# A change to a kernel

A Trainium2 kernel in Tile. Each change is traced through the code before it is run; then its result is given, and at the end why.

## The inputs

From the reference program:

~~~python
D_MODEL = 1024
BATCH = 1
SEQ = 1024
DEPTH = 1
CTX_LEN = 256
GRID_W = 64
CHUNK = 128
ROWS_PER_CHUNK = CHUNK // GRID_W
MIX_W = D_MODEL
S5_W = D_MODEL // 4
GM_W = MIX_W - S5_W
GM_HEAD_DIM = 128
GM_HEADS = GM_W // GM_HEAD_DIM
S5_GROUP = 16
S5_GROUPS = S5_W // S5_GROUP
S5_STATE = 64
IN_COLS = S5_W + 2 * GM_W
N_EXPERTS = 16
CAPACITY_FACTOR = 2
D_FF = 2816
ALPHA = (2.0 * DEPTH) ** 0.25
BETA = (8.0 * DEPTH) ** -0.25
LN_EPS = 1e-6
kernel_name = 'hybrid_gmlp_s5_ecmoe_prefix_dit_block'
_first_inputs = setup_inputs
_narrow_inputs = setup_inputs
~~~

The reference program's inputs, by name, type and shape:

~~~text
x: float32 [1, 1024, 1024]
c: float32 [1, 1024]
ctx: float32 [1, 256, 1024]
c_ctx: float32 [1024]
w_ada: float32 [1, 1024, 6144]
b_ada: float32 [1, 6144]
w_in: float32 [1, 1024, 1792]
gm_ws: float32 [1, 6, 128, 128]
gm_bs: float32 [1, 6, 128]
s5_a_re: float32 [1, 2, 16, 64]
s5_a_im: float32 [1, 2, 16, 64]
s5_log_step: float32 [1, 2, 16]
s5_b_re: float32 [1, 2, 16, 64, 16]
s5_b_im: float32 [1, 2, 16, 64, 16]
s5_c_re: float32 [1, 2, 16, 16, 64]
s5_c_im: float32 [1, 2, 16, 16, 64]
s5_d: float32 [1, 16, 16]
s5_w_glu: float32 [1, 256, 256]
s5_b_glu: float32 [1, 256]
w_out: float32 [1, 1024, 1024]
ln1_g: float32 [1, 1024]
ln1_b: float32 [1, 1024]
w_router: float32 [1, 1024, 16]
moe_w_gate: float32 [1, 16, 1024, 2816]
moe_w_up: float32 [1, 16, 1024, 2816]
moe_w_down: float32 [1, 16, 2816, 1024]
ln2_g: float32 [1, 1024]
ln2_b: float32 [1, 1024]
~~~

## The kernel

This version passes the check below. Parts that the changes do not touch are left out, as marked.

~~~python
import collections
import itertools
import math
from contextlib import ExitStack
import concourse.bass as bass
import concourse.tile as tile
from concourse import mybir
from concourse._compat import with_exitstack
F32 = mybir.dt.float32
F32R = mybir.dt.float32r
BF = mybir.dt.bfloat16
I32 = mybir.dt.int32
AF = mybir.ActivationFunctionType
OP = mybir.AluOpType
PSUM = bass.MemoryType.PSUM
D = 1024
SEQ = 1024
NT = SEQ // 128
E = 16
DFF = 2816
ALPHA = 2.0 ** 0.25
LN_EPS = 1e-6
MAGIC = 12582912.0
PI = math.pi
PPE = 33
# ... lines 26 to 28 left out
AHEAD = 3
NH = 4
NR = 1
FREE = 0, 4, 0, 2, 0, 0, 1, 1
FREE2 = 1
LASTMM = (0, 0), (0, 1), (1, 0), (1, 1), (2, 0), (3, 0), (2, 1), (3, 1)
STEPS = 3
WAIT = 20
LATE = 519, 520
YAT = 7
YSUM = 4
FINAL = 525
BYDVE = 0, 1
SPREAD = 22
WHOLE = 0, 2, 4, 6, 10, 12, 16, 18, 525, 526, 527
SMALL = [("ident", 128), ("combo", 130), ("before", 128), ("cc", 16), ("b_ada", 48), ("gm_bs", 6), ("b_glu", 2),
         ("w_router", 128), ("dcol", 8), ("id2", 16), ("tidx", 8), ("pidx", 1), ("slots", 128)]
LAG = 1, 2, 3, 4
HOLD = 0
EARLY = 2
HDVE = (1,)
def bc(ap, shape):
    return ap.to_broadcast(shape)
class S5:
    def __init__(self, nc, pool, psum, psum_tr, ident, id2, dcol):
        self.nc, self.ps, self.ptr = nc, psum, psum_tr
        self.ident, self.id2, self.dcol = ident, id2, dcol
        self.half = [pool, pool]
    def more(self, pool):
        self.half[1] = pool
    def t(self, name, *shape, tag=None, q=0):
        return self.half[q % 2].tile([128, *shape], F32, name=name, tag=tag or name)
# ... lines 61 to 74 left out
    def cmul(self, o, a, b, t):
        v = self.nc.vector
        v.tensor_tensor(t[0], a[0], b[0], OP.mult)
        v.tensor_tensor(t[1], a[1], b[1], OP.mult)
        v.tensor_tensor(t[2], a[0], b[1], OP.mult)
        v.tensor_tensor(t[3], a[1], b[0], OP.mult)
        v.tensor_tensor(o[0], t[0], t[1], OP.subtract)
        v.tensor_tensor(o[1], t[2], t[3], OP.add)
    def powers(self, out, base, n, t, sq):
# ... lines 84 to 87 left out
        v.tensor_copy(out[1][:, :, 1:2], base[1])
        k, i, cur = 2, 0, base
        while k < n:
            nxt = (sq[0][:, :, i:i + 1], sq[1][:, :, i:i + 1])
            self.cmul(nxt, cur, cur, [x[:, :, 0:1] for x in t])
            m = min(k, n - k)
            self.cmul([o[:, :, k:k + m] for o in out], [o[:, :, 0:m] for o in out],
# ... lines 95 to 98 left out
    def flip(self, out, src, n, order):
        for c in range(2):
            o = out[c].rearrange("p (q d r) k -> p q d r k", q=4, d=2)
            s = src[c].rearrange("p (q d r) k -> p q d r k", q=4, d=2)
            for d in range(2):
                x = s[:, :, d, :, 0:n]
                self.nc.vector.tensor_copy(o[:, :, d], x if order[d] > 0 else x[:, :, :, ::-1])
    def load(self, src):
        self.par = self.t("par", 4, 160, tag="z0").rearrange("p a b -> p (a b)")
        self.nc.sync.dma_start(self.par[:, 0:560], src[:, 0:560])
    def load_c(self, src):
        self.pc = self.t("pc", 2, 256).rearrange("p a b -> p (a b)")
        self.nc.sync.dma_start(self.pc, src[:, 560:1072])
# ... lines 112 to 207 left out
    def tmps(self, *shape):
        n = math.prod(shape)
        x = [self.t(f"tmp{i}", 320)[:, 0:n] for i in range(2)]
        if len(shape) == 3:
            return [y.rearrange("p (a b c) -> p a b c", a=shape[0], b=shape[1]) for y in x]
        return [y.rearrange("p (a b) -> p a b", a=shape[0]) for y in x]
    def cmul2(self, o, a, b, conj=False):
        v = self.nc.vector
        for c in range(0, o[0].shape[1], 2):
# ... lines 217 to 227 left out
    def lift_b(self, q):
        c = slice(4 * q, 4 * q + 4)
        sh = [128, 4, 8, 16]
        self.bl = [self.t(f"bl{i}", 4, 8, 16, tag=f"bp{i}", q=q) for i in range(2)]
        yield from self.cmul2(self.bl, [bc(x[:, c, :, None], sh) for x in self.pb],
                              [bc(x[:, c, None, :], sh) for x in self.bb])
        for i in range(2):
            for gp in range(2):
                rows = slice(64 * gp, 64 * gp + 64)
                self.nc.vector.tensor_scalar(self.bz[i][rows, :, 16 * gp:16 * gp + 16], self.bb[i][rows, c],
                                             -1.0 if i else 1.0, None, op0=OP.mult)
    def turn_b(self):
        blT = [self.t(f"blT{i}", 4, 128) for i in range(2)]
        for i in range(2):
            ps = self.ptr()
            for k in range(4):
                self.nc.tensor.transpose(ps[:, k * 128:(k + 1) * 128], self.bl[i][:, k].rearrange("p j h -> p (j h)"),
                                         self.ident)
            self.nc.scalar.activation(blT[i].rearrange("p c x -> p (c x)"), ps, AF.Copy)
        return blT
    def lift_c(self, q):
        c = slice(4 * q, 4 * q + 4)
        sh = [128, 4, 9, 16]
        cri = [self.pc[:, 256 * i:256 * i + 256].rearrange("p (c h) -> p c h", h=16) for i in range(2)]
        self.cx = [self.t(f"cx{i}", 4, 9, 16, q=q) for i in range(2)]
        yield from self.cmul2(self.cx, [bc(x[:, c, :, None], sh) for x in self.pa],
                              [bc(x[:, c, None, :], sh) for x in cri])
    def phasors(self, q):
        c = slice(4 * q, 4 * q + 4)
        sh = [128, 4, 10, 16]
        e = [self.t(f"e{i}", 4, 160, q=q) for i in range(2)]
        yield from self.cmul2([x.rearrange("p c (a b) -> p c a b", a=10) for x in e],
                   [bc(x[:, c, :, None], sh) for x in self.ea], [bc(x[:, c, None, :], sh) for x in self.eb])
        return e
# ... lines 262 to 358 left out
def block_kernel(ctx: ExitStack, tc: tile.TileContext, a: dict, out: bass.AP):
    nc = tc.nc
    v, act, pe, pool = nc.vector, nc.scalar, nc.tensor, nc.gpsimd
    dram = ctx.enter_context(tc.tile_pool(name="dram", bufs=1, space=bass.MemoryType.DRAM))
    K = ctx.enter_context(tc.tile_pool(name="consts", bufs=1))
    S_ = ctx.enter_context(tc.tile_pool(name="slots", bufs=1))
    ctx.enter_context(tc.manual_schedule())
    pp = tc.tile_pool(name="psum", bufs=1, space=PSUM)
    banks = {"pool": pp.__enter__(), "mm": 2, "sp": 2, "tr": 2, "ac": 1, "rk": 1}
    def bank(name):
        return banks["pool"].tile([128, 512], F32, name=name, bufs=banks[name])
    def mm():
        return bank("mm")
    def trp():
        return bank("tr")
    def acp():
        return bank("ac")
    turn = itertools.cycle(("ac", "rk"))
    def acp2():
        return bank(next(turn))
    x_d = a["x"].rearrange("(t p) d -> t p d", p=128)
    mix_d = dram.tile([NT, 128, 768], F32, name="mix_d")
    n2_d = dram.tile([SEQ, D], F32, name="n2_d")
    tz_d = dram.tile([4, 32, 512], F32, name="tz_d")
    g_d = dram.tile([2, D], F32, name="g_d")
    acc_d = dram.tile([SEQ, D], F32, name="acc_d")
# ... lines 385 to 387 left out
    for h in range(1, 6):
        for i in range(2):
            if h < 4:
                ada_at[pair] = len(src)
                src += [a["w_ada"][8 + 2 * pair], a["w_ada"][9 + 2 * pair]]
                pair += 1
            if h < 5 and i == 0:
                w_at[h + 1] = len(src)
                src.append(a["w_in"][h + 2])
    wo_at = len(src)
    src += [a["w_out"][i] for i in (1, 2, 3, 0)]
    n_pre = len(src)
    seq = []
    for e in range(E):
        for n in range(6):
            g = 2 if n < 5 else 1
            b = e * PPE + n * 6
            seq += [(e, n, "g", j, b + j) for j in range(g)]
            seq += [(e, n, "u", j, b + g + j) for j in range(g)]
            if n:
                seq += [(e, n - 1, "d", j, b - 2 + j) for j in range(2)]
        seq += [(e, 5, "d", 0, e * PPE + 32)]
    queue = [("w", i) for i in range(len(seq))]
    late = [("l2", 0), ("last", 0)] + [("acc", i) for i in range(NT // 2)]
    for i, item in itertools.zip_longest(LATE, late):
        queue.insert(i or len(queue), item)
    queue = [("gate", i) for i in range(4)] + queue
    load_item = {"w": lambda t, i, eng: eng.dma_start(t, a["w_moe"][seq[i][4]]),
                 "gate": lambda t, i, eng: eng.dma_start(t, a["w_ada"][20 + i])}
    raw = {}
    state = {"next": 0}
    turns = dict.fromkeys(("big", "raw", "wh", "wl"), 0)
    free = collections.deque((S_, f"s{i}") for i in (8, 9, 10, 12))
    held = {}
    def slot(name, kind, shape, dtype=F32):
        first, n = {"big": (0, 8), "raw": (8, 2), "wh": (10, 2), "wl": (12, 2)}[kind]
        i = first + turns[kind] % n
        turns[kind] += 1
        return S_.tile(shape, dtype, name=name, tag=f"s{i}")
    def load_next(eng=nc.sync):
        i = state["next"]
        if i < n_pre:
            raw[i] = slot("raw", "big" if i < 8 else "raw", [128, 2048])
            nc.sync.dma_start(raw[i], src[i])
        elif i < n_pre + len(queue):
            item = queue[i - n_pre]
            held[item] = pl, tag = free.popleft()
            raw[item] = pl.tile([128, 2048], F32, name="raw", tag=tag)
            load_item[item[0]](raw[item], item[1], eng)
        state["next"] = i + 1
    def load_to(n, eng=nc.sync):
        while state["next"] < n_pre + n:
            load_next(eng)
    sp = K.tile([128, a["small"].shape[1]], F32, name="sp")
    nc.sync.dma_start(sp, a["small"])
    off = {}
    o = 0
# ... lines 445 to 447 left out
    ident, combo, before = off["ident"], off["combo"], off["before"]
    bcol = off["b_ada"].rearrange("p (c o) -> p c o", o=1)
    w_r = off["w_router"].rearrange("p (k e) -> p k e", e=E)
    mhalf = K.tile([128, 8], F32, name="mhalf")
    v.memset(mhalf, -0.5)
    def stats(x, st, mv, rstd, w=512):
        for i in range(x.shape[1] // w):
            v.bn_stats(st[:, i], x[:, i * w:(i + 1) * w])
        end_stats(st, mv, rstd)
    def end_stats(st, mv, rstd):
        v.bn_aggr(mv, st)
        pool.tensor_scalar(rstd, mv[:, 1:2], LN_EPS, None, op0=OP.add)
        pool.tensor_tensor(rstd, rstd, mhalf[:, 0:1], OP.pow)
    def open_pool(name, side=None):
        c = tc.tile_pool(name=name, bufs=1, side=side) if side else tc.tile_pool(name=name, bufs=1)
        return c, c.__enter__()
    def close(c):
        c.__exit__(None, None, None)
    def finish_stats(st):
        mv = K.tile([128, 2], F32, name="mv", bufs=3)
        rstd = K.tile([128, 1], F32, name="rstd", bufs=3)
        end_stats(st, mv, rstd)
        return mv, rstd
    def row_stats(x):
        st = K.tile([128, 2, 6], F32, name="st", bufs=3)
        for i in range(2):
            v.bn_stats(st[:, i], x[:, i * 512:(i + 1) * 512])
        return finish_stats(st)
# ... lines 476 to 484 left out
    NI = len(items)
    tok, turned, xm = {}, {}, {}
    def tok_load(i):
        if i >= NI:
            return
        kind, t = items[i]
        xt = X_.tile([128, D], F32, name="xt", bufs=3)
        nc.sync.dma_start(xt, x_d[t] if kind == "x" else a["ctx"][t * 128:(t + 1) * 128])
        tok[i] = [xt, None]
    def tok_stats(i):
        if i < NI:
            tok[i][1] = row_stats(tok[i][0])
    def tok_norm(i):
        if i < NI:
            xt, (mv, rstd) = tok[i]
            v.tensor_scalar(xt, xt, mv[:, 0:1], rstd, op0=OP.subtract, op1=OP.mult)
    def tok_turn(i):
        if i >= NI:
            return
        xt = tok.pop(i)[0]
        turned[i] = []
        for half in range(2):
            p = trp()
            for c in range(4):
                k = 4 * half + c
                pe.transpose(p[:, c * 128:(c + 1) * 128], xt[:, k * 128:(k + 1) * 128], ident)
            turned[i].append(p)
    def take(i):
        kind, t = items[i]
        s = slice(t % 2 * 128, t % 2 * 128 + 128)
        return [x[:, :, s] for x in xm[kind, t // 2]]
    def tok_mod(i):
# ... lines 517 to 523 left out
        for half, p in enumerate(turned.pop(i)):
            t = X_.tile([128, 4, 128], F32, name="xmt", bufs=2)
# ... lines 526 to 532 left out
    def ada_piece(i, p):
        t = raw.pop(i).rearrange("p (k n) -> p k n", k=8)
        for r in range(2):
            for c in range(4):
                k = 2 * c + r
                pe.matmul(p[32 * c:32 * c + 32], s_t[:, k, :], t[:, k, :], start=(r == 0), stop=(r == 1),
                          tile_position=(0, 32 * c))
    def ada_pair(i, j, pl, tag, bufs):
        p = mm()
        ada_piece(i, p[:, 0:256])
        ada_piece(j, p[:, 256:512])
        rows = pl.tile([128, 512], F32, name="arow", tag=tag, bufs=bufs)
        act.activation(rows, p, AF.Copy)
        return rows
    def conv_w(i):
        h = slot("wh", "wh", [128, 8, 256], F32R)
        l = slot("wl", "wl", [128, 8, 256], F32R)
        t = raw[i].rearrange("p (k n) -> p k n", k=8)
        act.activation(h, t, AF.Copy)
        v.tensor_tensor(l, t, h.bitcast(F32), OP.subtract)
        return h, l
    def proj(p, xh, xl, w):
        for k in range(8):
            pe.matmul(p, xh[:, k], w[0][:, k], start=(k == 0), stop=False)
            pe.matmul(p, xh[:, k], w[1][:, k], start=False, stop=False)
            pe.matmul(p, xl[:, k], w[0][:, k], start=False, stop=(k == 7))
    zk = Z_.tile([128, 8, 256], F32, name="zk")
    def z_s5(i):
        kind, t = items[i]
        if kind == "c":
            t += 6
        p = mm()
        proj(p[:, 0:256], *take(i), ws5)
        z = X_.tile([128, 256], F32, name="zs5", bufs=2)
        act.activation(z, p[:, 0:256], AF.Copy)
        pool.dma_start(zk[t * 16:(t + 1) * 16], z)
    def by_group(q, t, s):
        act.activation(t[s], zk.rearrange("p j (g h) -> p g j h", h=16)[s, 4 * q:4 * q + 4, ::-1], AF.Copy)
        return t.rearrange("p g j h -> p g (j h)")
    ctx_done, lat_done = [], []
    ready, driven, built, read = [], [], [], []
    def lifted(q):
        yield from s5.lift_b(q)
        yield from s5.lift_c(q)
        while len(driven) < q:
            yield "pause"
        blT = s5.turn_b()
        e = yield from s5.phasors(q)
        ready.append((e, blT))
        yield from s5.toeplitz(q, act.dma_start, tz_d)
        built.append((s5.T, s5.cx))
    def lift_flow():
# ... lines 585 to 587 left out
        U = A_.tile([128, 16, 160], F32, name="U")
        u.append(U)
        c = slice(96, 128)
        for q2 in range(2):
            zts = [by_group(2 * q2 + q, A_.tile([128, 4, 8, 16], F32, name="zt", tag=f"bp{q}"), c) for q in range(2)]
# ... lines 593 to 605 left out
    def s5_flow():
        while not lat_done or not u:
            yield "pause"
        U = u[0]
        for q2 in range(2):
            zts = [by_group(2 * q2 + q, H_.tile([128, 4, 8, 16], F32, name="zt", bufs=2), slice(0, 128))
# ... lines 612 to 619 left out
        yk = Z_.tile([128, 8, 256], F32, name="yk", tag="zk")
        yield "pause"
        for q in range(4):
# ... lines 623 to 628 left out
            P = s5.P
# ... lines 630 to 639 left out
        G_ = later["G"]
        gT = G_.tile([128, 2, SEQ], F32, name="gT")
        wglu = G_.tile([128, 2, 256], F32, name="wglu")
# ... lines 643 to 655 left out
        halves = [(ch, slice(512 * b, 512 * b + 512), (acp2, trp)[b]()) for b in range(2) for ch in range(2)]
# ... lines 657 to 661 left out
        for ch, s, p in halves:
            sg = G_.tile([128, 512], F32, name="sg", bufs=4)
# ... lines 664 to 675 left out
    flows = [lift_flow(), s5_flow()]
    left = [0.0]
    def pull(n):
        left[0] = min(left[0], 0.0) + n
        for f in flows[::-1]:
            while left[0] > 0:
                y = next(f, "pause")
                if y == "pause":
                    break
                left[0] -= y or 1.0
    for _ in range(8):
# ... lines 687 to 693 left out
    s_t = K.tile([128, 8, 32], F32, name="s_t")
    v.memset(s_t, 0.0)
    act.activation(s_t[:, :, 0:2], off["cc"].rearrange("p (k c) -> p k c", c=2), AF.Silu)
    mod1 = K.tile([128, 16, 2], F32, name="mod1")
    mod2 = K.tile([128, 16], F32, name="mod2")
# ... lines 699 to 706 left out
    ws = W_.tile([128, 6, 128], F32, name="ws")
# ... lines 708 to 722 left out
    def head_a(h, t):
        p = mm()
        proj(p[:, 0:256], *take(t + 2), wc)
        uv = W_.tile([128, 256], F32, name="uv", bufs=LAG[3] + 2)
        act.activation(uv, p[:, 0:256], AF.Gelu_apprx_tanh)
        live[h, t] = [uv]
    def head_s(h, t):
        st = W_.tile([128, 1, 6], F32, name="hst", bufs=3)
        mv = W_.tile([128, 2], F32, name="hmv", bufs=3)
        rstd = W_.tile([128, 1], F32, name="hrstd", bufs=3)
        stats(live[h, t][0][:, 128:256], st, mv, rstd, 128)
        live[h, t] += [mv, rstd]
    def head_n(h, t):
        uv, mv, rstd = live[h, t]
        v.tensor_scalar(uv[:, 128:256], uv[:, 128:256], mv[:, 0:1], rstd, op0=OP.subtract, op1=OP.mult)
    def head_p(h, t):
        p = bank("sp")
        pe.matmul(p[:, 0:128], ws[:, h, :], live[h, t][0][:, 128:256], start=True, stop=True)
        live[h, t].append(p)
    def head_m(h, t):
        uv, _, _, p = live.pop((h, t))
        u = uv[:, 0:128]
        v.scalar_tensor_tensor(u, p[:, 0:128], off["gm_bs"][:, h:h + 1], u, op0=OP.add, op1=OP.mult)
        stored.append((mix_d[t, :, h * 128:(h + 1) * 128], u))
    units = [(h, t) for h in range(6) for t in range(NT)]
    NU = len(units)
    def unit(i):
        if i < NU:
            head_a(*units[i])
        for f, lag in zip((head_s, head_n, head_p), LAG):
            if 0 <= i - lag < NU:
                f(*units[i - lag])
        if stored:
            act.dma_start(*stored.pop(0))
        if 0 <= i - LAG[3] < NU:
            head_m(*units[i - LAG[3]])
    arows = {}
    def ada_a(n):
        arows[n] = ada_pair(ada_at[n], ada_at[n] + 1, H_, "arow", 1)
        load_next()
        load_next()
# ... lines 764 to 779 left out
    halves = [slice(0, 512), slice(512, 1024)]
    wo, wo_slots = {}, []
    def conv_wo(i):
        t = raw[wo_at + i].rearrange("p (k n) -> p k n", k=2)
        wo_slots.append([(S_, f"s{(turns['big'] + n) % 8}") for n in range(2)])
        h, l = [slot(n, "big", [128, 2, D], F32R) for n in ("woH", "woL")]
        act.activation(h, t, AF.Copy)
        v.tensor_tensor(l, t, h.bitcast(F32), OP.subtract)
        k = 2 * ((i + 1) % 4)
        wo[k] = h[:, 0], l[:, 0]
        wo[k + 1] = h[:, 1], l[:, 1]
    loaded = {}
    def b_load(t):
        ml = B_.tile([128, 768], F32, name="ml", bufs=2)
        nc.sync.dma_start(ml, mix_d[t])
        xt = B_.tile([128, D], F32, name="xr", bufs=3)
        nc.sync.dma_start(xt, x_d[t])
        loaded[t] = ml, xt
    mixT = {}
    def b_tr(t):
        ml = loaded[t][0]
        mh = B_.tile([128, 6, 128], F32R, name="mh", bufs=2)
        mL = B_.tile([128, 6, 128], F32R, name="mL", bufs=2)
        for c0, n in ((0, 4), (4, 2)):
            p = trp()
            for c in range(n):
                pe.transpose(p[:, c * 128:(c + 1) * 128], ml[:, (c0 + c) * 128:(c0 + c + 1) * 128], ident)
            x = p[:, 0:n * 128].rearrange("p (c k) -> p c k", c=n)
            act.activation(mh[:, c0:c0 + n], x, AF.Copy)
            v.tensor_tensor(mL[:, c0:c0 + n], x, mh[:, c0:c0 + n].bitcast(F32), OP.subtract)
        mixT[t] = mh, mL
    def b_mm(t, half, between=None):
# ... lines 812 to 828 left out
        for i, (k2, half) in enumerate(LASTMM):
# ... lines 830 to 869 left out
    for i in range(NT, NU):
# ... lines 871 to 888 left out
        if len(read) == 4 and not later:
# ... lines 890 to 893 left out
            g1row = B_.tile([128, D], F32, name="g1row")
# ... lines 895 to 899 left out
    for _ in flows[1]:
# ... lines 901 to 904 left out
    R_ = ctx.enter_context(tc.tile_pool(name="route", bufs=1))
    pb2, B2_ = open_pool("phaseB2")
    aff = K.tile([128, NT, E], F32, name="aff")
    rank = K.tile([128, NT, E], F32, name="rank")
    aux = K.tile([128, NT, E, 5], BF, name="aux")
    ones1 = K.tile([128, 1], BF, name="ones1")
    v.memset(ones1, 1.0)
    w_rm = B2_.tile([128, 8, E], F32, name="w_rm")
# ... lines 913 to 916 left out
    shift_r = B2_.tile([1, E], F32, name="shift_r")
    v.tensor_copy(shift_r, p[0:1, 0:E])
    ones32 = B2_.tile([1, 128], F32, name="ones32")
# ... lines 920 to 924 left out
    def b_res(t, half, p):
        if half == 0:
            live_r[t] = [B_.tile([128, D], F32, name="r", bufs=2), None]
            st = K.tile([128, 2, 6], F32, name="st", bufs=3)
            live_r[t][1] = st
        r, st = live_r[t]
# ... lines 931 to 937 left out
    def b_ln(t, store=True):
        r, (mv, rstd) = live_r[t]
        v.scalar_tensor_tensor(r, r, mv[:, 0:1], l1g, op0=OP.subtract, op1=OP.mult)
        v.scalar_tensor_tensor(r, r, rstd, l1b, op0=OP.mult, op1=OP.add)
        act.activation(accst[:, t % 2], r, AF.Copy, scale=ALPHA)
        if store:
            b_store(t)
        live_r[t][1] = row_stats(r)
    def b_store(t):
        act.dma_start(acc_d[t * 128:(t + 1) * 128], accst[:, t % 2])
    def b_norm(t):
        r, (mv, rstd) = live_r.pop(t)
        n2 = B2_.tile([128, D], F32, name="n2", bufs=2)
        v.tensor_scalar(n2, r, mv[:, 0:1], rstd, op0=OP.subtract, op1=OP.mult)
        nc.sync.dma_start(n2_d[t * 128:(t + 1) * 128], n2)
        live_n[t] = n2
    def mod_experts(out, p, k, dve):
        if dve:
            v.tensor_scalar(out, p, mod2[:, 8 + k:9 + k], mod2[:, k:k + 1], op0=OP.mult, op1=OP.add)
        else:
            act.activation(out, p, AF.Identity, scale=mod2[:, 8 + k:9 + k], bias=mod2[:, k:k + 1])
    def b_route_a(t, dve=HDVE):
        n2 = live_n.pop(t)
        hT = [B2_.tile([128, 512], F32, name=f"hT{i}", bufs=2) for i in range(2)]
        for half in range(2):
# ... lines 963 to 971 left out
    def b_route_b(t):
        hT = live_h.pop(t)
        p = acp()
        for k in range(8):
            pe.matmul(p[:, 0:E], hT[k // 4][:, 128 * (k % 4):128 * (k % 4) + 128], w_rm[:, k], start=(k == 0),
                      stop=False)
        pe.matmul(p[:, 0:E], ones32, shift_r, start=False, stop=True)
        live_p[t] = p
    def b_soft(t):
        p = live_p.pop(t)
        sm = B2_.tile([128, 4], F32, name="sm", bufs=2)
        res = B2_.tile([128, E], F32, name="res", bufs=2)
        x = aff[:, t]
        v.tensor_reduce(sm[:, 0:1], p[:, 0:E], axis=mybir.AxisListType.X, op=OP.max)
        v.tensor_scalar(x, p[:, 0:E], sm[:, 0:1], None, op0=OP.subtract)
        act.activation(x, x, AF.Exp)
        v.tensor_reduce(sm[:, 1:2], x, axis=mybir.AxisListType.X, op=OP.add)
        v.reciprocal(sm[:, 2:3], sm[:, 1:2])
        v.tensor_scalar(x, x, sm[:, 2:3], None, op0=OP.mult)
        live_aff[t] = res
    def split_gate(t):
        res, x = live_aff.pop(t), aff[:, t]
        v.tensor_copy(aux[:, t, :, 2], x)
        v.tensor_tensor(res, x, aux[:, t, :, 2], OP.subtract)
        v.tensor_copy(aux[:, t, :, 3], res)
        v.tensor_tensor(res, res, aux[:, t, :, 3], OP.subtract)
        v.tensor_copy(aux[:, t, :, 4], res)
    row = B2_.tile([128, NT, 128], F32, name="affrow")
    ranks = []
    def rank_t(t):
        p = trp()
        pe.transpose(p[:, 0:128], aff[:, t, 0:1].to_broadcast([128, 128]), ident)
        act.activation(row[:, t], p[:, 0:128], AF.Copy)
    def rank_a(t):
        gt = B2_.tile([128, 2 * NT, 128], BF, name="gt")
        if t:
            v.tensor_tensor(gt[:, NT + 1:NT + 1 + t], bc(row[:, t:t + 1], [128, t, 128]),
                            bc(aff[:, 0:t, 0:1], [128, t, 128]), OP.is_le)
        s = aff[:, t, 0:1]
        v.tensor_scalar(gt[:, 0:t + 1], row[:, 0:t + 1], s, None, op0=OP.is_lt)
        v.scalar_tensor_tensor(gt[:, NT], row[:, t], s, before, op0=OP.is_equal, op1=OP.mult)
        live_gt[t] = gt
    def rank_b(t):
        if t == 0:
            ranks.append(bank("rk"))
        p, gt = ranks[0], live_gt.pop(t)
        for c in range(t + 1):
            pe.matmul(p[:, c:c + 1], gt[:, c], ones1, start=(t == 0), stop=False)
        for c in range(t):
            pe.matmul(p[:, t:t + 1], gt[:, NT + 1 + c], ones1, start=False, stop=False)
        pe.matmul(p[:, t:t + 1], gt[:, NT], ones1, start=False, stop=(t == NT - 1))
    accst = Z_.tile([128, 2, D], F32, name="accst", tag="zk")
    l1g = B2_.tile([128, D], F32, name="l1g")
    l1b = B2_.tile([128, D], F32, name="l1b")
# ... lines 1026 to 1055 left out
    def gate2(i, pl, tag, bufs):
        items = [("gate", 2 * i + j) for j in range(2)]
        arows[6 + i] = ada_pair(*items, pl, tag, bufs)
        free.extend(held[j] for j in items)
    def between(i):
        for _ in range(FREE[i]):
# ... lines 1062 to 1073 left out
    for half, p in enumerate(b_mm_last(t, between)):
# ... lines 1075 to 1082 left out
    for _ in range(FREE2):
# ... lines 1084 to 1102 left out
    C_ = ctx.enter_context(tc.tile_pool(name="phaseC", bufs=1))
    pp = tc.tile_pool(name="psumC", bufs=1, space=PSUM)
# ... lines 1105 to 1108 left out
    def rank_rest():
        scr = C_.tile([128, 1024], F32, name="scr", tag="place")
# ... lines 1111 to 1121 left out
        def count(m, n):
            p = bank("rk")
            q = p[:, 0:n * E].rearrange("p (c e) -> p c e", e=E)
            for t in range(NT):
                pe.matmul(q, onesb, m[:, t], start=(t == 0), stop=(t == NT - 1))
            return q
        def ahead(m):
            p = bank("rk")
            q = p[:, 0:NT * E].rearrange("p (t e) -> p t e", e=E)
            pe.matmul(q, beforeb, m, start=True, stop=False)
            for t in range(NT - 1):
                pe.matmul(q[:, t + 1:], onesb, bc(m[:, t:t + 1], [128, NT - 1 - t, E]), start=False,
                          stop=(t == NT - 2))
            return q
# ... lines 1136 to 1154 left out
        for _ in range(11):
# ... lines 1156 to 1171 left out
        v.tensor_scalar(rank[:, :, 1:E], key[:, :, 1:E], 1024.0, None, op0=OP.add)
    route = {}
    def route_flow(e):
        oh = R_.tile([128, NT, 128], BF, name="oh", bufs=1)
        if e:
            v.tensor_tensor(oh, bc(slots[:, None, :], [128, NT, 128]), bc(rank[:, :, e:e + 1], [128, NT, 128]),
                            OP.is_equal)
        else:
            for c in range(NT):
                v.tensor_scalar(oh[:, c], slots, rank[:, c, 0:1], None, op0=OP.is_equal)
        yield
        p = trp()
        for c in range(NT):
            pe.matmul(p[:, 0:5], oh[:, c], aux[:, c, e, :], start=(c == 0), stop=(c == NT - 1))
        ax = R_.tile([128, 8], F32, name="ax", bufs=3)
        idx = R_.tile([128, 1], I32, name="idx", bufs=3)
        v.tensor_copy(ax[:, 1:5], p[:, 1:5])
        v.scalar_tensor_tensor(idx, p[:, 0:1], 128.0, ax[:, 1:2], op0=OP.mult, op1=OP.add)
        v.tensor_tensor(ax[:, 5:6], ax[:, 2:3], ax[:, 3:4], OP.add)
        v.tensor_tensor(ax[:, 6:7], ax[:, 5:6], ax[:, 4:5], OP.add)
        xg = C_.tile([128, D], F32, name="xg", tag="yt")
        pool.indirect_dma_start(out=xg, out_offset=None, in_=n2_d,
                                in_offset=bass.IndirectOffsetOnAxis(ap=idx[:, :1], axis=0))
        for i in range(WAIT if e > 1 else 5):
            yield "gather" if i == 0 else None
        XH = C_.tile([128, 8, 128], F32R, name="XH", bufs=2)
        XL = C_.tile([128, 8, 128], F32R, name="XL", bufs=2)
        ts = []
        for half in range(2):
            p = trp()
            for c in range(4):
                k = 4 * half + c
                pe.transpose(p[:, c * 128:(c + 1) * 128], xg[:, k * 128:(k + 1) * 128], ident)
            t = C_.tile([128, 4, 128], F32, name="xgt", tag="arow", bufs=2)
            for c in range(4):
                mod_experts(t[:, c], p[:, c * 128:(c + 1) * 128], 4 * half + c, e == 0 and half)
            ts.append(t)
            yield
        for half in range(2):
            s = slice(4 * half, 4 * half + 4)
            act.activation(XH[:, s], ts[half], AF.Copy)
            v.tensor_tensor(XL[:, s], ts[half], XH[:, s].bitcast(F32), OP.subtract)
        route[e] = XH, XL, ax, idx, ts
    def load_acc(t, i, eng):
        for u in range(2):
            r = 256 * i + 128 * u
            nc.sync.dma_start(t[:, D * u:D * u + D], acc_d[r:r + 128])
    def load_last(t, i, eng):
        idx = route[E - 1][3]
        pool.indirect_dma_start(out=t[:, 0:D], out_offset=None, in_=acc_d,
                                in_offset=bass.IndirectOffsetOnAxis(ap=idx[:, :1], axis=0))
    load_item |= {"acc": load_acc, "last": load_last, "l2": lambda t, i, eng: None}
    l2rows = []
    def spread_l2():
        l2 = raw["l2", 0]
        for i in range(2):
            for m in halves:
                p = mm()
                r = slice(32 * i, 32 * i + 1)
                pe.matmul(p, combo[r, 2:130], l2rows[0][r, m], start=True, stop=True)
                act.activation(l2[:, D * i:][:, m], p, AF.Copy)
    out_f = out.rearrange("o t d -> (o t) d")
    def last_stats(x, dve):
        if dve:
            mv, rstd = row_stats(x)
            yield mv[:, 0:1], rstd
            yield
            return
        st = C_.tile([128, 5], F32, name="fst", bufs=4)
        act.activation(R_.tile([128, D], BF, name="junk", tag="oh"), x, AF.Copy, accum_out=st[:, 0:1])
        pool.tensor_scalar(st[:, 1:2], st[:, 0:1], 1.0 / D, None, op0=OP.mult)
        pool.tensor_scalar(st[:, 4:5], st[:, 0:1], -1.0 / D, None, op0=OP.mult)
        yield st[:, 1:2], st[:, 3:4]
        act.activation(R_.tile([128, D], BF, name="junk", tag="oh"), x, AF.Square, bias=st[:, 4:5], scale=1.0,
                       accum_out=st[:, 2:3])
        pool.tensor_scalar(st[:, 3:4], st[:, 2:3], 1.0 / D, LN_EPS, op0=OP.mult, op1=OP.add)
        pool.tensor_tensor(st[:, 3:4], st[:, 3:4], mhalf[:, 0:1], OP.pow)
        yield
    def last_flow():
        l2g, l2b = raw["l2", 0][:, 0:D], raw["l2", 0][:, D:]
        yt = C_.tile([128, D], F32, name="yt")
        work = [raw["acc", t // 2][:, D * (t % 2):][:, 0:D] for t in range(NT)]
        work.insert(YAT, yt)
        flows, sts, n = [], [], 0
        def stats_first(i):
            if i < len(work):
                flows.append(last_stats(work[i], i in BYDVE))
                sts.append(next(flows[i]))
        def norm_last(i):
            for m in [slice(0, D)] if i + 1 < len(work) else halves:
                x = work[i][:, m]
                v.scalar_tensor_tensor(x, x, sts[i][1], l2b[:, m], op0=OP.mult, op1=OP.add)
                if i != YAT:
                    t = i - (i > YAT)
                    nc.sync.dma_start(out_f[128 * t:128 * t + 128, m], x)
        def norm_first(i):
            v.scalar_tensor_tensor(work[i], work[i], sts[i][0], l2g, op0=OP.subtract, op1=OP.mult)
        stats_first(0)
        stats_first(1)
        next(flows[0])
        yield
        next(flows[1])
        norm_first(0)
        yield
        norm_first(1)
        norm_last(0)
        yield
        stats_first(2)
        for i in range(2, len(work)):
            if i == YSUM:
                for half, m in enumerate(halves):
                    v.scalar_tensor_tensor(yt[:, m], cur["y"][half], ax[:, 6:7], g2row[:, m], op0=OP.mult, op1=OP.mult)
                v.tensor_tensor(yt, yt, raw["last", 0][:, 0:D], OP.add)
            stats_first(i + 1)
            next(flows[i])
            norm_first(i)
            norm_last(i - 1)
        norm_last(len(work) - 1)
        pool.indirect_dma_start(out=out_f, out_offset=bass.IndirectOffsetOnAxis(ap=route[E - 1][3][:, :1], axis=0),
                                in_=yt, in_offset=None)
        yield
    conv = {}
    cpos = [0]
    def conv_next():
        if cpos[0] >= len(seq):
            return
        i = cpos[0]
        cpos[0] += 1
        x = raw.pop(("w", i))
        if i in WHOLE:
            conv[i] = x, None
            return
        h = C_.tile([128, 2048], F32R, name="eh", bufs=NH)
        pl, tag = spare[0]
        l = pl.tile([128, 2048], F32R, name="el", tag=tag)
        spare[0], held["w", i] = held["w", i], spare[0]
        act.activation(h, x, AF.Copy)
        v.tensor_tensor(l, x, h.bitcast(F32), OP.subtract)
        conv[i] = h, l
    at = {q[:4]: i for i, q in enumerate(seq)}
    def hidden_t(n):
        hs = cur.pop(("hid", n))
        nk = 4 if n < 5 else 2
        p = trp()
        for c in range(nk):
            pe.transpose(p[:, c * 128:(c + 1) * 128], hs[:, c * 128:(c + 1) * 128], ident)
        if at[e, n, "d", 0] in WHOLE:
            t = C_.tile([128, 512], F32, name="t", tag="tH", bufs=2)
            act.activation(t[:, 0:nk * 128], p[:, 0:nk * 128], AF.Copy)
            cur["t", n] = t, None
            return
        tH = C_.tile([128, 512], F32R, name="tH", bufs=2)
        tL = C_.tile([128, 512], F32R, name="tL", bufs=2)
        act.activation(tH[:, 0:nk * 128], p[:, 0:nk * 128], AF.Copy)
        v.tensor_tensor(tL[:, 0:nk * 128], p[:, 0:nk * 128], tH[:, 0:nk * 128].bitcast(F32), OP.subtract)
        cur["t", n] = tH, tL
    ranking = rank_rest()
    for y in route_flow(0):
        if y == "gather":
            gate2(1, C_, "hs", 2)
            for k in range(max(EARLY, STEPS)):
                if k < STEPS:
                    next(ranking)
                if k < EARLY:
                    conv_next()
            while free:
                load_next(pool)
    for _ in range(AHEAD - EARLY):
        conv_next()
    nxt = None
    cur = {}
    n_scat = 0
    for i, (e, n, kind, j, _) in enumerate(seq):
        XH, XL, ax, idx, XW = route[e]
        if n == 0 and kind == "g" and j == 0:
            nxt = itertools.chain(iter([None] * HOLD) if e == 0 else (), ranking if e == 0 else (), route_flow(e + 1) if e + 1 < E else ())
            cur["y"] = [acp(), acp()]
        h, l = conv.pop(i)
        if kind == "g" and j == 1 and n > 0:
            hidden_t(n - 1)
        if kind == "d" and n > 2 and j == 1:
            hidden_t(n + 1)
        if kind in "gu":
            if j == 0:
                cur[kind] = mm()
            w = 512 if n < 5 else 256
            kk = 2048 // w
            hh = h.rearrange("p (k n) -> p k n", k=kk)
            p = cur[kind][:, 0:w]
            if l is not None:
                ll = l.rearrange("p (k n) -> p k n", k=kk)
            for c in range(kk):
                k = kk * j + c
                if l is None:
                    pe.matmul(p, XW[k // 4][:, k % 4], hh[:, c], start=(k == 0), stop=(k == 7))
                    continue
                pe.matmul(p, XH[:, k], hh[:, c], start=(k == 0), stop=False)
                pe.matmul(p, XH[:, k], ll[:, c], start=False, stop=False)
                pe.matmul(p, XL[:, k], hh[:, c], start=False, stop=(k == 7))
            if k == 7 and kind == "g":
                hs = C_.tile([128, 512], F32, name="hs", bufs=2)
                act.activation(hs[:, 0:w], p, AF.Silu)
                cur["hs"] = hs
            elif k == 7:
                hs = cur["hs"]
                v.tensor_tensor(hs[:, 0:w], p, hs[:, 0:w], OP.mult)
                cur["hid", n] = hs
        else:
            tH, tL = cur["t", n]
            hh = h.rearrange("p (k n) -> p k n", k=2)
            if l is not None:
                ll = l.rearrange("p (k n) -> p k n", k=2)
            for c in range(2):
                k = 2 * j + c
                first = n == 0 and k == 0
                last = n == 5 and k == 1
                sl = slice(k * 128, (k + 1) * 128)
                for half in range(2):
                    y = cur["y"][half]
                    m = slice(512 * half, 512 * half + 512)
                    if l is None:
                        pe.matmul(y, tH[:, sl], hh[:, c, m], start=first, stop=last)
                        continue
                    pe.matmul(y, tH[:, sl], hh[:, c, m], start=first, stop=False)
                    pe.matmul(y, tH[:, sl], ll[:, c, m], start=False, stop=False)
                    pe.matmul(y, tL[:, sl], hh[:, c, m], start=False, stop=last)
            if n == 5:
                if e == E - 1:
                    break
                yt = C_.tile([128, D], F32, name="yt", bufs=1)
                for half in range(2):
                    m = slice(512 * half, 512 * half + 512)
                    v.scalar_tensor_tensor(yt[:, m], cur["y"][half], ax[:, 6:7], g2row[:, m], op0=OP.mult,
                                           op1=OP.mult)
                pool.indirect_dma_start(out=acc_d, out_offset=bass.IndirectOffsetOnAxis(ap=idx[:, :1], axis=0),
                                        in_=yt, in_offset=None, compute_op=OP.add)
        free.append(held["w", i])
        load_next()
        if i == 0:
            ada_b(7)
        if i == 8:
            g2row = C_.tile([128, D], F32, name="g2row")
            nc.sync.dma_start(g2row, bc(g_d[1:2], [128, D]))
        if i == len(seq) - 60:
            l2rows.append(C_.tile([128, D], F32, name="l2rows", tag="place"))
            for r in range(2):
                nc.sync.dma_start(l2rows[0][32 * r:32 * r + 1], a["lnrows"][2 + r:3 + r])
        if i == len(seq) - SPREAD:
            spread_l2()
        if i == FINAL:
            tail = last_flow()
        if i >= FINAL:
            next(tail)
        next(nxt, None)
        conv_next()
        if n == 5 and kind == "d":
            for _ in nxt:
                pass
    for _ in tail:
        pass
    pp.__exit__(None, None, None)
def kernel(**inputs):
    import numpy as _np
# ... lines 1435 to 1441 left out
    def kp(w):
        return w.reshape(-1, 128, w.shape[1]).transpose(1, 0, 2)
    def split(w, n):
        p, k, m = w.shape
        return w.reshape(p, k, m // n, n).transpose(2, 0, 1, 3).reshape(m // n, p, k * n)
# ... lines 1447 to 1454 left out
    for h in range(6):
        s = slice(128 * h, 128 * h + 128)
        chunks.append(_np.concatenate([u[:, :, s], vv[:, :, s]], axis=2))
    arr["w_in"] = _np.stack([c.reshape(128, 2048) for c in chunks])
    arr["gm_ws"] = g["gm_ws"][0].transpose(2, 0, 1)
    arr["w_glu"] = kp(g["s5_w_glu"][0])
    arr["w_out"] = kp(g["w_out"][0]).reshape(128, 4, 2, D).transpose(1, 0, 2, 3).reshape(4, 128, 2048)
    arr["lnrows"] = _np.concatenate([g["ln1_g"], g["ln1_b"], g["ln2_g"], g["ln2_b"]], axis=0)
    def cols(m):
        m = m.reshape(2, 4, 2, 2, 64, *m.shape[3:])
        m = _np.moveaxis(m, (3, 4, 1, 0, 2), (0, 1, 2, 3, 4))
        return m.reshape(128, -1)
    ls = _np.broadcast_to(g["s5_log_step"][0][:, :, None], (2, 16, 64))
    arr["s5par"] = _np.concatenate(
        [cols(g["s5_a_re"][0]), cols(g["s5_a_im"][0]), cols(ls), cols(g["s5_b_re"][0]), cols(g["s5_b_im"][0]),
         cols(g["s5_c_re"][0].transpose(0, 1, 3, 2)), cols(g["s5_c_im"][0].transpose(0, 1, 3, 2))], axis=1)
    combo = _np.zeros((128, 130), f32)
    for r in range(4):
# ... lines 1473 to 1478 left out
    id2[0:32] = _np.tile(_np.eye(16, dtype=f32), (2, 1))
# ... lines 1480 to 1514 left out
    for name, x in arr.items():
        x = con(x)
        arrays[f"in_{name}"] = x
        args[name] = nc.dram_tensor(f"in_{name}", x.shape, _mybir.dt.from_np(x.dtype), kind="ExternalInput").ap()
    o = nc.dram_tensor("out_0", (1, SEQ, D), _mybir.dt.float32, kind="ExternalOutput").ap()
# ... lines 1520 to 1524 left out
~~~

## The check

Each version is built for the chip and then run in the instruction-level simulator with its race detector on. The run must end, and the outputs must be finite and agree with the reference within bounds. A version can fail by a data race, a semaphore race, a deadlock, NaN or inf, wrong values, a read of memory that it has not written, or a refusal by the build. The simulator fills memory that was never written with NaN and refuses most reads of bytes that still belong to an earlier tile. Tile gives a tile its slot at its first write; tiles of one tag take their slots in the order in which the code first writes them, while other ready work may be reordered; a deadlock over slots is found when the kernel is built.

## Change 1, to the kernel above

~~~diff
--- before.py
+++ after.py
@@ -34,13 +34,10 @@
 LASTMM = (0, 0), (0, 1), (1, 0), (1, 1), (2, 0), (3, 0), (2, 1), (3, 1)
 STEPS = 3
 WAIT = 20
-LATE = 519, 520
-YAT = 7
-YSUM = 4
-FINAL = 525
-BYDVE = 0, 1
-SPREAD = 22
-WHOLE = 0, 2, 4, 6, 10, 12, 16, 18, 525, 526, 527
+LATE = 494
+FINAL = range(507, 527, 2)
+SPREAD = 28
+WHOLE = 0, 2, 4, 6, 10, 12, 16, 18, 508, 511, 514, 517, 520, 523, 525, 526, 527
 SMALL = [("ident", 128), ("combo", 130), ("before", 128), ("cc", 16), ("b_ada", 48), ("gm_bs", 6), ("b_glu", 2),
          ("w_router", 128), ("dcol", 8), ("id2", 16), ("tidx", 8), ("pidx", 1), ("slots", 128)]
 LAG = 1, 2, 3, 4
@@ -409,8 +406,7 @@
         seq += [(e, 5, "d", 0, e * PPE + 32)]
     queue = [("w", i) for i in range(len(seq))]
     late = [("l2", 0), ("last", 0)] + [("acc", i) for i in range(NT // 2)]
-    for i, item in itertools.zip_longest(LATE, late):
-        queue.insert(i or len(queue), item)
+    queue[LATE:LATE] = late
     queue = [("gate", i) for i in range(4)] + queue
     load_item = {"w": lambda t, i, eng: eng.dma_start(t, a["w_moe"][seq[i][4]]),
                  "gate": lambda t, i, eng: eng.dma_start(t, a["w_ada"][20 + i])}
@@ -1212,15 +1208,13 @@
             act.activation(XH[:, s], ts[half], AF.Copy)
             v.tensor_tensor(XL[:, s], ts[half], XH[:, s].bitcast(F32), OP.subtract)
         route[e] = XH, XL, ax, idx, ts
-    def load_acc(t, i, eng):
-        for u in range(2):
-            r = 256 * i + 128 * u
-            nc.sync.dma_start(t[:, D * u:D * u + D], acc_d[r:r + 128])
-    def load_last(t, i, eng):
-        idx = route[E - 1][3]
-        pool.indirect_dma_start(out=t[:, 0:D], out_offset=None, in_=acc_d,
-                                in_offset=bass.IndirectOffsetOnAxis(ap=idx[:, :1], axis=0))
-    load_item |= {"acc": load_acc, "last": load_last, "l2": lambda t, i, eng: None}
+    load_item |= dict.fromkeys(("acc", "last", "l2"), lambda t, i, eng: None)
+    def load_late():
+        for i in range(NT // 2):
+            pool.dma_start(raw["acc", i].rearrange("p (u d) -> p u d", u=2),
+                           acc_d[256 * i:256 * i + 256].rearrange("(u p) d -> p u d", u=2))
+        pool.indirect_dma_start(out=raw["last", 0][:, 0:D], out_offset=None, in_=acc_d,
+                                in_offset=bass.IndirectOffsetOnAxis(ap=route[E - 1][3][:, :1], axis=0))
     l2rows = []
     def spread_l2():
         l2 = raw["l2", 0]
@@ -1231,65 +1225,46 @@
                 pe.matmul(p, combo[r, 2:130], l2rows[0][r, m], start=True, stop=True)
                 act.activation(l2[:, D * i:][:, m], p, AF.Copy)
     out_f = out.rearrange("o t d -> (o t) d")
-    def last_stats(x, dve):
-        if dve:
-            mv, rstd = row_stats(x)
-            yield mv[:, 0:1], rstd
-            yield
-            return
-        st = C_.tile([128, 5], F32, name="fst", bufs=4)
-        act.activation(R_.tile([128, D], BF, name="junk", tag="oh"), x, AF.Copy, accum_out=st[:, 0:1])
-        pool.tensor_scalar(st[:, 1:2], st[:, 0:1], 1.0 / D, None, op0=OP.mult)
-        pool.tensor_scalar(st[:, 4:5], st[:, 0:1], -1.0 / D, None, op0=OP.mult)
-        yield st[:, 1:2], st[:, 3:4]
-        act.activation(R_.tile([128, D], BF, name="junk", tag="oh"), x, AF.Square, bias=st[:, 4:5], scale=1.0,
-                       accum_out=st[:, 2:3])
-        pool.tensor_scalar(st[:, 3:4], st[:, 2:3], 1.0 / D, LN_EPS, op0=OP.mult, op1=OP.add)
-        pool.tensor_tensor(st[:, 3:4], st[:, 3:4], mhalf[:, 0:1], OP.pow)
-        yield
     def last_flow():
         l2g, l2b = raw["l2", 0][:, 0:D], raw["l2", 0][:, D:]
+        work = [raw["acc", t // 2][:, D * (t % 2):][:, 0:D] for t in range(NT)]
+        sts, stores = [], []
+        for k in range(NT + 2):
+            if k < NT:
+                st = C_.tile([128, 5], F32, name="fst", bufs=4)
+                sts.append(st)
+                act.activation(R_.tile([128, D], BF, name="junk", tag="oh"), work[k], AF.Copy, accum_out=st[:, 0:1])
+                pool.tensor_scalar(st[:, 1:2], st[:, 0:1], 1.0 / D, None, op0=OP.mult)
+                pool.tensor_scalar(st[:, 4:5], st[:, 0:1], -1.0 / D, None, op0=OP.mult)
+            if 0 < k <= NT:
+                st = sts[k - 1]
+                act.activation(R_.tile([128, D], BF, name="junk", tag="oh"), work[k - 1], AF.Square, bias=st[:, 4:5],
+                               scale=1.0, accum_out=st[:, 2:3])
+                pool.tensor_scalar(st[:, 3:4], st[:, 2:3], 1.0 / D, LN_EPS, op0=OP.mult, op1=OP.add)
+                pool.tensor_tensor(st[:, 3:4], st[:, 3:4], mhalf[:, 0:1], OP.pow)
+            if k > 1:
+                x, st = work[k - 2], sts[k - 2]
+                v.scalar_tensor_tensor(x, x, st[:, 1:2], l2g, op0=OP.subtract, op1=OP.mult)
+                v.scalar_tensor_tensor(x, x, st[:, 3:4], l2b, op0=OP.mult, op1=OP.add)
+                stores.append((128 * (k - 2), x))
+            if state["next"] == n_pre + len(queue):
+                while stores:
+                    r, x = stores.pop(0)
+                    nc.sync.dma_start(out_f[r:r + 128], x)
+            yield
+    def last_rows():
+        l2g, l2b = raw["l2", 0][:, 0:D], raw["l2", 0][:, D:]
         yt = C_.tile([128, D], F32, name="yt")
-        work = [raw["acc", t // 2][:, D * (t % 2):][:, 0:D] for t in range(NT)]
-        work.insert(YAT, yt)
-        flows, sts, n = [], [], 0
-        def stats_first(i):
-            if i < len(work):
-                flows.append(last_stats(work[i], i in BYDVE))
-                sts.append(next(flows[i]))
-        def norm_last(i):
-            for m in [slice(0, D)] if i + 1 < len(work) else halves:
-                x = work[i][:, m]
-                v.scalar_tensor_tensor(x, x, sts[i][1], l2b[:, m], op0=OP.mult, op1=OP.add)
-                if i != YAT:
-                    t = i - (i > YAT)
-                    nc.sync.dma_start(out_f[128 * t:128 * t + 128, m], x)
-        def norm_first(i):
-            v.scalar_tensor_tensor(work[i], work[i], sts[i][0], l2g, op0=OP.subtract, op1=OP.mult)
-        stats_first(0)
-        stats_first(1)
-        next(flows[0])
-        yield
-        next(flows[1])
-        norm_first(0)
-        yield
-        norm_first(1)
-        norm_last(0)
-        yield
-        stats_first(2)
-        for i in range(2, len(work)):
-            if i == YSUM:
-                for half, m in enumerate(halves):
-                    v.scalar_tensor_tensor(yt[:, m], cur["y"][half], ax[:, 6:7], g2row[:, m], op0=OP.mult, op1=OP.mult)
-                v.tensor_tensor(yt, yt, raw["last", 0][:, 0:D], OP.add)
-            stats_first(i + 1)
-            next(flows[i])
-            norm_first(i)
-            norm_last(i - 1)
-        norm_last(len(work) - 1)
-        pool.indirect_dma_start(out=out_f, out_offset=bass.IndirectOffsetOnAxis(ap=route[E - 1][3][:, :1], axis=0),
-                                in_=yt, in_offset=None)
-        yield
+        st = K.tile([128, 2, 6], F32, name="st", bufs=3)
+        for half, m in enumerate(halves):
+            v.scalar_tensor_tensor(yt[:, m], cur["y"][half], ax[:, 6:7], g2row[:, m], op0=OP.mult, op1=OP.mult)
+            v.tensor_tensor(yt[:, m], yt[:, m], raw["last", 0][:, m], OP.add)
+            v.bn_stats(st[:, half], yt[:, m])
+        mv, rstd = finish_stats(st)
+        v.scalar_tensor_tensor(yt, yt, mv[:, 0:1], l2g, op0=OP.subtract, op1=OP.mult)
+        v.scalar_tensor_tensor(yt, yt, rstd, l2b, op0=OP.mult, op1=OP.add)
+        pool.indirect_dma_start(out=out_f, out_offset=bass.IndirectOffsetOnAxis(ap=idx[:, :1], axis=0), in_=yt,
+                                in_offset=None)
     conv = {}
     cpos = [0]
     def conv_next():
@@ -1326,6 +1301,7 @@
         v.tensor_tensor(tL[:, 0:nk * 128], p[:, 0:nk * 128], tH[:, 0:nk * 128].bitcast(F32), OP.subtract)
         cur["t", n] = tH, tL
     ranking = rank_rest()
+    tail = last_flow()
     for y in route_flow(0):
         if y == "gather":
             gate2(1, C_, "hs", 2)
@@ -1381,22 +1357,22 @@
             hh = h.rearrange("p (k n) -> p k n", k=2)
             if l is not None:
                 ll = l.rearrange("p (k n) -> p k n", k=2)
-            for c in range(2):
+            for half, c in itertools.product(range(2), range(2)):
                 k = 2 * j + c
                 first = n == 0 and k == 0
                 last = n == 5 and k == 1
                 sl = slice(k * 128, (k + 1) * 128)
-                for half in range(2):
-                    y = cur["y"][half]
-                    m = slice(512 * half, 512 * half + 512)
-                    if l is None:
-                        pe.matmul(y, tH[:, sl], hh[:, c, m], start=first, stop=last)
-                        continue
-                    pe.matmul(y, tH[:, sl], hh[:, c, m], start=first, stop=False)
-                    pe.matmul(y, tH[:, sl], ll[:, c, m], start=False, stop=False)
-                    pe.matmul(y, tL[:, sl], hh[:, c, m], start=False, stop=last)
+                y = cur["y"][half]
+                m = halves[half]
+                if l is None:
+                    pe.matmul(y, tH[:, sl], hh[:, c, m], start=first, stop=last)
+                    continue
+                pe.matmul(y, tH[:, sl], hh[:, c, m], start=first, stop=False)
+                pe.matmul(y, tH[:, sl], ll[:, c, m], start=False, stop=False)
+                pe.matmul(y, tL[:, sl], hh[:, c, m], start=False, stop=last)
             if n == 5:
                 if e == E - 1:
+                    last_rows()
                     break
                 yt = C_.tile([128, D], F32, name="yt", bufs=1)
                 for half in range(2):
@@ -1416,19 +1392,17 @@
             l2rows.append(C_.tile([128, D], F32, name="l2rows", tag="place"))
             for r in range(2):
                 nc.sync.dma_start(l2rows[0][32 * r:32 * r + 1], a["lnrows"][2 + r:3 + r])
+        if i == len(seq) - PPE:
+            load_late()
         if i == len(seq) - SPREAD:
             spread_l2()
-        if i == FINAL:
-            tail = last_flow()
-        if i >= FINAL:
+        if i in FINAL:
             next(tail)
         next(nxt, None)
         conv_next()
         if n == 5 and kind == "d":
             for _ in nxt:
                 pass
-    for _ in tail:
-        pass
     pp.__exit__(None, None, None)
 def kernel(**inputs):
     import numpy as _np
~~~

### Trace

1. The diff, in order.
   - Constants: `LATE = 494`, `FINAL = range(507, 527, 2)`, `SPREAD = 28`. `WHOLE` gains 508, 511, 514, 517, 520, 523.
   - Queue: the six late items go in as one block at weight index 494, so slots of `S_` are taken earlier.
   - `load_item`: "acc" and "last" become no-op loads, as "l2" already was. `load_late` fills four `acc` tiles and `last` from `acc_d` on the gpsimd queue.
   - `last_stats` is removed. `last_flow` is rewritten as ten steps over `work`, `fst` (bufs 4), `junk` (tag `oh`) and a `stores` list.
   - `last_rows` is new: tiles `yt` and `st`, a read of `cur["y"]`, and the indirect scatter to `out_f`.
   - `tail = last_flow()` is created early.
   - The down-projection loop has `half` outside `c`; `last_rows()` is called before `break`.
   - `load_late()` runs at `i == len(seq) - PPE`, and `next(tail)` runs when `i in FINAL`. The closing `for _ in tail` is removed.

2. Positions. `len(seq)` is 16*33 = 528. The last expert starts at 495: n=0 takes 495..498; n=1 takes 499..504; n=2 takes 505..510; n=3 takes 511..516; n=4 takes 517..522; n=5 takes 523 (g), 524 (u), 525 and 526 (d of 4), 527 (d of 5). `load_late` runs at i=495 and `spread_l2` at i=500. The steps of `tail` run at 507, 509, ..., 525: ten values for `range(NT + 2)`, which is also ten.

3. Do the new `WHOLE` indices mix operands wrongly? 508, 514, 520 are u with j=1 (k=4..7); 511, 517 are g with j=0 (k=0..3); 523 is g with k 0..3 of width 256. At 523, `kk` is 8, so k runs 0..7 and both start and stop occur. 511 starts its bank once at k=0, and 512 continues with start False. `XW` is `ts` of expert 15, and no later `route_flow` reuses its tag. Both operands are F32 in the unsplit branch. None is a "d" item, so `hidden_t` still chooses by 525 and 527. Nothing breaks.

4. Does the swapped matmul loop disturb accumulation? Each `half` has its own bank from `acp()`. For j=0 the order is half 0 c 0, half 0 c 1, half 1 c 0, half 1 c 1. `first` holds once per bank at k=0 and `last` once per bank at k=1 of n=5. The Trainium skill's PSUM page says that the start clears bits over a bank and the quadrants written, so two banks do not affect each other. Closed.

5. Do the acc tiles exist, and hold the right values, at i=495? `raw["acc", 3]` is weight-queue entry 499. Every iteration loads one item, and `free` alone is visibly given s8, s9, s10, s12, with more slots returned in partly hidden code; with four or more slots in flight, 500 items are reached by i=495. Expert 14's scatter was written at i=494 on the same `acc_d`, so Tile has a tracked write before the tracked read. Expert 15 does not scatter to `acc_d`. `route[15][3]` is complete because `for _ in nxt` drains at 494. The late slots are never appended to `free`, so no later tile takes them. The first writes come after those of the older tiles with the same tag.

6. Are `l2`, `fst` and `junk` sound? `l2rows` is filled at i=468; `spread_l2` at 500 follows the Silu read of bank "g" there, and the next `cur["u"]` is taken at 501. The first read of `l2g` is at 509. Three `fst` tiles are live at once, against bufs 4. `junk` reuses tag `oh`, whose last matmuls belong to expert 15's routing. The ACTIVATE and gpsimd operands of `last_flow` are all in SBUF. These close.

7. Does `last_rows` read written bytes? `cur["y"]` ends at i=527, `raw["last", 0]` was gathered at 495, and `ax` and `idx` are expert 15's. `yt` is written before `bn_stats`. Closed.

8. Are all eight row blocks stored? The store is guarded:
   `if state["next"] == n_pre + len(queue):`
   `load_next` is fully printed and ends with `state["next"] = i + 1` outside both branches, so the counter keeps rising after the queue is exhausted. The loop calls `load_next()` on every iteration, without a condition, until the break. The equality therefore holds after exactly one iteration, called i*. The suspicion is whether i* can be the iteration where every block has been appended.

9. Bounding i*. Block 7 is appended at k=9, which is i=525. So a complete flush needs i* = 525. The last queue entry is ("w", 527), since the late block now sits in the middle. `conv_next` is AHEAD=3 ahead: after iteration i it pops weight i+3, so iteration 524 executes `raw.pop(("w", 527))`. That entry must have been loaded by the `load_next()` of iteration 524 or earlier. The counter has therefore reached `n_pre + len(queue)` by i=524, and i* is at most 524. At i=525 it is at least one too large. This holds for any number of slots; hidden callers cannot alter it, as none runs near the end.

10. With numbers. `len(queue)` is 4+528+6 = 538. With N items in flight, the counter less `n_pre` after iteration i is 4+N+i+1, so i* = 533-N. With the 14 `S_` tags and one as `spare`, N would be 13 and i* = 520, which is even and not in `FINAL`: no block is ever stored. With N=12, i* = 521, k=7, and blocks 0..5 go out. The best possible case is i* = 523, k=8, blocks 0..6. The exact N rests on left-out lines, but block 7 is missing in every case.

11. Does another line store the rest? The draining `for _ in tail` is gone, and it would not store anyway. `last_rows` scatters only the 128 rows chosen by expert 15. Rows 896..1023 of `out_f` are otherwise unwritten. Expert 15 could cover them all only if its 128 chosen tokens were exactly that block, which routing by affinity does not give. The hidden lines after the kernel body belong to the host wrapper.

12. Ranking. No earlier race, slot cycle or illegal operand was found in the changed code. The missing stores are certain on every schedule. Memory never written holds NaN in the simulator, so the output is expected to contain NaN over at least most rows of the last block, and probably over most of the tensor. A less likely presentation is finite wrong values, if the output buffer starts at zero. The forecast is a failure by NaN in the output.

Verdict before the run: it produces NaN or inf (chance of passing: 4 in 100).

### Result

The version produced NaN or inf.

~~~text
output 0 (1, 1024, 1024): relative error nan (under 2e-2 is asked for); farthest at (0, 640, 0): nan for 6.245261192321777; 340992 of 1048576 elements are not finite
~~~

## Trying a fix

Steps 8 to 10 found this. The message's 340992 elements are 333 rows of 1024; row 640 starts block 5. Blocks 5 to 7 hold 384 rows, so `last_rows` likely covered the other 51. The equality therefore held at i=519, k=6. The guard must stay true afterwards.

~~~diff
--- before.py
+++ after.py
@@ -1248,5 +1248,5 @@
                 v.scalar_tensor_tensor(x, x, st[:, 3:4], l2b, op0=OP.mult, op1=OP.add)
                 stores.append((128 * (k - 2), x))
-            if state["next"] == n_pre + len(queue):
+            if state["next"] >= n_pre + len(queue):
                 while stores:
                     r, x = stores.pop(0)
~~~

With `>=`, the stores still wait until the whole queue has been issued. Blocks 0 to 4 go out at 519, then one block each at 521, 523 and 525, all before `last_rows` scatters over `out_f`, so Tile can order those overlapping writes. No tile or slot is added. The remaining risk is a wrong finite value that the NaN hid, such as in the late loads or the statistics, which the trace found sound. A pass is expected. Chance of passing: 95 in 100.

The patched version passed the check.

The run confirms that no other fault the check catches was hidden behind the missing stores; the patched version was not run on a chip. The patch cures the fault: the stores still wait for the last queued load, and it gives up no part of the change. Draining `stores` without a test at `k == NT + 1`, before the `yield`, should also serve, though that was not run; a drain after `last_rows` would overwrite the rows that it scattered. That the flush came at i=519 is inferred from the row count, not shown by either run.

## Why change 1 failed

The rule comes from the code: a flush that must catch entries appended at later steps needs a test that is true at some run of the flush after the last append. `if state["next"] == n_pre + len(queue):` reads a counter that `load_next` raises without a bound, so it holds after one iteration only. Before the change, `norm_last` issued each block's store as soon as the block was done, with no counter test. A chip would be harmed too, since no DMA writes the lost rows; what they would then hold was not run.

The trace in hindsight. The forecast was right. Steps 8 and 9 decided it: equality holds once, before block 7 is appended.

Step 3, "523 is g with k 0..3 of width 256", is false: `kk` is 8 there, so k runs 0..7, as its next sentence says. Step 6, "The first read of `l2g` is at 509", is false: `k > 1` first holds at k = 2, i = 511. Step 12, "probably over most of the tensor", is false: 333 of 1024 rows were not finite.

Step 10's N = 13, with the flush at 520, was a guess over left-out lines. The result fits N = 14, since 533 - 14 = 519, and five blocks stored.

The result settles the doubt about a zero-filled output. The patched version's pass shows that steps 3 to 7 hid no fault that the check catches. The trace named no second fault.

To carry over. When final stores are deferred into a list and flushed on a progress counter, find the iteration where the last entry is appended and check that the flush test holds there or at a later run of the flush; an equality on a counter that keeps rising holds only once.
